# Expert output path in the MoE loop for experts with two token tiles: split-half staging buffers, scatter banks, and the semaphores between ScalarE, TensorE and VectorE

A Trainium2 kernel in raw Bass, reviewed for correctness before it was run.

## The reference

~~~python
import math
import jax
import jax.numpy as jnp
from jax import lax
import numpy as np
D_MODEL = 1024
BATCH = 1
SEQ = 256
DEPTH = 2
CHUNK = 64
Q_BLOCK = 128
HEAD_DIM = 64
ROPE_THETA = 10000.0
EPS = 1e-6
A_HEADS = 4
A_VDIM = 2 * HEAD_DIM
B_HEADS = 8
C_CHANNELS = 512
CONV_WIDTH = 31
D_HEADS = 8
LEFT_CHUNKS = 8
BAND_CHUNKS = LEFT_CHUNKS + 1
BAND = BAND_CHUNKS * CHUNK
MAX_REL = 128
D_FF = 2816
N_EXPERTS = 8
TOP_K = 2
D_FF_EXPERT = 3584
N_PAIR = DEPTH // 2
A_QK = A_HEADS * 2 * HEAD_DIM
A_V = A_HEADS * A_VDIM
B_W = B_HEADS * HEAD_DIM
D_W = D_HEADS * HEAD_DIM
EVEN_SPLITS = (A_QK, A_QK, A_V, B_W, B_W, B_W)
ODD_SPLITS = (C_CHANNELS, C_CHANNELS, D_W, D_W, D_W)
EVEN_IN = sum(EVEN_SPLITS)
ODD_IN = sum(ODD_SPLITS)
EVEN_MIX = A_V + B_W
ODD_MIX = C_CHANNELS + D_W
kernel_name = 'hybrid_streaming_diff_stickbreak_conformer_moe'
def _split(a, widths):
    cuts = [int(c) for c in np.cumsum(widths)[:-1]]
    return jnp.split(a, cuts, axis=-1)
def rmsnorm(x, g):
    xf = x.astype(jnp.float32)
    y = xf * lax.rsqrt(jnp.mean(xf * xf, axis=-1, keepdims=True) + EPS)
    return (y * g.astype(jnp.float32)).astype(x.dtype)
def layernorm(x, g, b):
    xf = x.astype(jnp.float32)
    mu = jnp.mean(xf, axis=-1, keepdims=True)
    xc = xf - mu
    var = jnp.mean(xc * xc, axis=-1, keepdims=True)
    return (xc * lax.rsqrt(var + EPS) * g.astype(jnp.float32) + b.astype(jnp.float32)).astype(x.dtype)
def rope(x):
    s, d = x.shape[1], x.shape[-1]
    half = d // 2
    inv_freq = ROPE_THETA ** (-jnp.arange(half, dtype=jnp.float32) * 2.0 / d)
    ang = jnp.arange(s, dtype=jnp.float32)[:, None] * inv_freq[None, :]
    cos = jnp.cos(ang)[None, :, None, :]
    sin = jnp.sin(ang)[None, :, None, :]
    xf = x.astype(jnp.float32)
    x1, x2 = xf[..., :half], xf[..., half:]
    return jnp.concatenate([x1 * cos - x2 * sin, x2 * cos + x1 * sin], axis=-1).astype(x.dtype)
def _block_split(a):
    b, s = a.shape[:2]
    return a.reshape(b, s // Q_BLOCK, Q_BLOCK, *a.shape[2:]).swapaxes(0, 1)
def _block_merge(a):
    nb, b, qb = a.shape[:3]
    return a.swapaxes(0, 1).reshape(b, nb * qb, *a.shape[3:])
def diff_attention(q, k, v, lam):
    b, s = q.shape[:2]
    scale = HEAD_DIM ** -0.5
    key_chunk = jnp.arange(s) // CHUNK
    def block(args):
        qb, start = args
        q_chunk = (start + jnp.arange(Q_BLOCK)) // CHUNK
        mask = key_chunk[None, :] <= q_chunk[:, None]
        scores = jnp.einsum('bqhd,bkhd->bhqk', qb, k, preferred_element_type=jnp.float32) * scale
        p = jax.nn.softmax(jnp.where(mask, scores, -jnp.inf), axis=-1)
        p = p.reshape(b, A_HEADS, 2, Q_BLOCK, s)
        p_diff = p[:, :, 0] - lam * p[:, :, 1]
        return jnp.einsum('bhqk,bkhd->bqhd', p_diff, v).astype(v.dtype)
    starts = jnp.arange(s // Q_BLOCK) * Q_BLOCK
    return _block_merge(lax.map(block, (_block_split(q), starts)))
def stick_breaking(q, k, v):
    b, s = q.shape[:2]
    scale = HEAD_DIM ** -0.5
    key_pos = jnp.arange(s)
    def block(args):
        qb, start = args
        q_pos = start + jnp.arange(Q_BLOCK)
        mask = key_pos[None, :] < q_pos[:, None]
        z = jnp.einsum('bqhd,bkhd->bhqk', qb, k, preferred_element_type=jnp.float32) * scale
        log_1m_beta = jnp.where(mask, jax.nn.log_sigmoid(-z), 0.0)
        rev = lax.cumsum(log_1m_beta, axis=3, reverse=True)
        after = jnp.pad(rev[..., 1:], ((0, 0), (0, 0), (0, 0), (0, 1)))
        weights = jnp.where(mask, jnp.exp(jax.nn.log_sigmoid(z) + after), 0.0)
        return jnp.einsum('bhqk,bkhd->bqhd', weights, v).astype(v.dtype)
    starts = jnp.arange(s // Q_BLOCK) * Q_BLOCK
    return _block_merge(lax.map(block, (_block_split(q), starts)))
def _rel_index():
    iq = np.arange(CHUNK)[:, None]
    key_off = np.arange(BAND)[None, :] - LEFT_CHUNKS * CHUNK
    return np.clip(iq - key_off, -MAX_REL, MAX_REL) + MAX_REL
def chunk_rel_attention(q, k, v, rel_table):
    b, s, h, dh = q.shape
    nc = s // CHUNK
    def band(a):
        a = a.reshape(b, nc, CHUNK, h, dh)
        a = jnp.pad(a, ((0, 0), (LEFT_CHUNKS, 0), (0, 0), (0, 0), (0, 0)))
        return jnp.stack([a[:, i:i + nc] for i in range(BAND_CHUNKS)], axis=2).reshape(b, nc, BAND, h, dh)
    k_band, v_band = band(k), band(v)
    qc = q.reshape(b, nc, CHUNK, h, dh)
    scores = jnp.einsum('bcqhd,bckhd->bhcqk', qc, k_band, preferred_element_type=jnp.float32) * (dh ** -0.5)
    bias = rel_table.astype(jnp.float32)[:, _rel_index()]
    scores = scores + bias[None, :, None]
    key_chunk = jnp.arange(nc)[:, None] - LEFT_CHUNKS + (jnp.arange(BAND) // CHUNK)[None, :]
    valid = (key_chunk >= 0)[:, None, :]
    p = jax.nn.softmax(jnp.where(valid, scores, -jnp.inf), axis=-1)
    out = jnp.einsum('bhcqk,bckhd->bcqhd', p, v_band)
    return out.reshape(b, s, h, dh).astype(q.dtype)
def even_mixer(h, w_in, lq1, lk1, lq2, lk2, subln_g, w_out, lambda_init):
    b, s, _ = h.shape
    qa, ka, va, qb, kb, vb = _split(h @ w_in, EVEN_SPLITS)
    qa = rope(qa.reshape(b, s, 2 * A_HEADS, HEAD_DIM))
    ka = rope(ka.reshape(b, s, 2 * A_HEADS, HEAD_DIM))
    va = va.reshape(b, s, A_HEADS, A_VDIM)
    f32 = jnp.float32
    lam = (jnp.exp(jnp.sum(lq1.astype(f32) * lk1.astype(f32)))
           - jnp.exp(jnp.sum(lq2.astype(f32) * lk2.astype(f32))) + lambda_init)
    oa = diff_attention(qa, ka, va, lam)
    oa = rmsnorm(oa, subln_g) * (1.0 - lambda_init)
    heads_b = lambda a: a.reshape(b, s, B_HEADS, HEAD_DIM)
    ob = stick_breaking(heads_b(qb), heads_b(kb), heads_b(vb))
    mixed = jnp.concatenate([oa.reshape(b, s, A_V), ob.reshape(b, s, B_W)], axis=-1)
    return mixed @ w_out
def odd_mixer(h, w_in, conv_w, conv_b, ln_g, ln_b, rel_table, w_out):
    b, s, _ = h.shape
    c_val, c_gate, qd, kd, vd = _split(h @ w_in, ODD_SPLITS)
    u = c_val * jax.nn.sigmoid(c_gate)
    c = lax.conv_general_dilated(
        u, conv_w.astype(u.dtype)[:, None, :], window_strides=(1,),
        padding=[(CONV_WIDTH - 1, 0)], dimension_numbers=('NWC', 'WIO', 'NWC'),
        feature_group_count=C_CHANNELS) + conv_b
    c = jax.nn.silu(layernorm(c, ln_g, ln_b))
    heads_d = lambda a: a.reshape(b, s, D_HEADS, HEAD_DIM)
    od = chunk_rel_attention(heads_d(qd), heads_d(kd), heads_d(vd), rel_table)
    mixed = jnp.concatenate([c, od.reshape(b, s, D_W)], axis=-1)
    return mixed @ w_out
def swiglu(h, w_gate, w_up, w_down):
    return (jax.nn.silu(h @ w_gate) * (h @ w_up)) @ w_down
def moe_swiglu(h, w_router, w_gate, w_up, w_down):
    b, s, d = h.shape
    t = h.reshape(b * s, d)
    logits = (t @ w_router).astype(jnp.float32)
    top_vals, top_idx = lax.top_k(logits, TOP_K)
    gates = jax.nn.softmax(top_vals, axis=-1)
    combine = jnp.sum(jax.nn.one_hot(top_idx, N_EXPERTS, dtype=jnp.float32) * gates[..., None], axis=1)
    combine = combine.astype(t.dtype)
    out = jnp.zeros_like(t)
    for e in range(N_EXPERTS):
        out = out + combine[:, e:e + 1] * swiglu(t, w_gate[e], w_up[e], w_down[e])
    return out.reshape(b, s, d)
def setup_inputs(seed: int = 0) -> dict:
    key = jax.random.key(seed)
    ks = iter(jax.random.split(key, 32))
    nrm = lambda shape, scale: jax.random.normal(next(ks), shape, jnp.float32) * scale
    gain = lambda shape: 1.0 + nrm(shape, 0.02)
    P = N_PAIR
    return {
        'x': nrm((BATCH, SEQ, D_MODEL), 1.0),
        'ev_norm_mix': gain((P, D_MODEL)),
        'ev_w_in': nrm((P, D_MODEL, EVEN_IN), D_MODEL ** -0.5),
        'ev_lambda_q1': nrm((P, HEAD_DIM), 0.1),
        'ev_lambda_k1': nrm((P, HEAD_DIM), 0.1),
        'ev_lambda_q2': nrm((P, HEAD_DIM), 0.1),
        'ev_lambda_k2': nrm((P, HEAD_DIM), 0.1),
        'ev_subln': gain((P, A_VDIM)),
        'ev_w_out': nrm((P, EVEN_MIX, D_MODEL), EVEN_MIX ** -0.5),
        'ev_norm_ffn': gain((P, D_MODEL)),
        'ev_ffn_gate': nrm((P, D_MODEL, D_FF), D_MODEL ** -0.5),
        'ev_ffn_up': nrm((P, D_MODEL, D_FF), D_MODEL ** -0.5),
        'ev_ffn_down': nrm((P, D_FF, D_MODEL), D_FF ** -0.5),
        'od_norm_mix': gain((P, D_MODEL)),
        'od_w_in': nrm((P, D_MODEL, ODD_IN), D_MODEL ** -0.5),
        'od_conv_w': nrm((P, CONV_WIDTH, C_CHANNELS), CONV_WIDTH ** -0.5),
        'od_conv_b': nrm((P, C_CHANNELS), 0.02),
        'od_conv_ln_g': gain((P, C_CHANNELS)),
        'od_conv_ln_b': nrm((P, C_CHANNELS), 0.02),
        'od_rel_bias': nrm((P, D_HEADS, 2 * MAX_REL + 1), 0.2),
        'od_w_out': nrm((P, ODD_MIX, D_MODEL), ODD_MIX ** -0.5),
        'od_norm_ffn': gain((P, D_MODEL)),
        'od_router': nrm((P, D_MODEL, N_EXPERTS), D_MODEL ** -0.5),
        'od_exp_gate': nrm((P, N_EXPERTS, D_MODEL, D_FF_EXPERT), D_MODEL ** -0.5),
        'od_exp_up': nrm((P, N_EXPERTS, D_MODEL, D_FF_EXPERT), D_MODEL ** -0.5),
        'od_exp_down': nrm((P, N_EXPERTS, D_FF_EXPERT, D_MODEL), D_FF_EXPERT ** -0.5),
        'final_norm': gain((D_MODEL,)),
    }
def reference(x, ev_norm_mix, ev_w_in, ev_lambda_q1, ev_lambda_k1, ev_lambda_q2, ev_lambda_k2,
              ev_subln, ev_w_out, ev_norm_ffn, ev_ffn_gate, ev_ffn_up, ev_ffn_down,
              od_norm_mix, od_w_in, od_conv_w, od_conv_b, od_conv_ln_g, od_conv_ln_b, od_rel_bias,
              od_w_out, od_norm_ffn, od_router, od_exp_gate, od_exp_up, od_exp_down, final_norm):
    for layer in range(DEPTH):
        i = layer // 2
        if layer % 2 == 0:
            lambda_init = 0.8 - 0.6 * math.exp(-0.3 * layer)
            x = x + even_mixer(rmsnorm(x, ev_norm_mix[i]), ev_w_in[i], ev_lambda_q1[i], ev_lambda_k1[i],
                               ev_lambda_q2[i], ev_lambda_k2[i], ev_subln[i], ev_w_out[i], lambda_init)
            x = x + swiglu(rmsnorm(x, ev_norm_ffn[i]), ev_ffn_gate[i], ev_ffn_up[i], ev_ffn_down[i])
        else:
            x = x + odd_mixer(rmsnorm(x, od_norm_mix[i]), od_w_in[i], od_conv_w[i], od_conv_b[i],
                              od_conv_ln_g[i], od_conv_ln_b[i], od_rel_bias[i], od_w_out[i])
            x = x + moe_swiglu(rmsnorm(x, od_norm_ffn[i]), od_router[i], od_exp_gate[i],
                               od_exp_up[i], od_exp_down[i])
    return rmsnorm(x, final_norm)
_drawn_inputs = setup_inputs
def setup_inputs(seed=0):
    import zlib
    import numpy as np
    out = dict(_drawn_inputs(seed))
    spreads = {}
    factors = {'ev_lambda_q2': 200.0,
     'od_conv_ln_g': 27.496,
     'od_conv_ln_b': 28.6,
     'final_norm': 21.896,
     'ev_subln': 3.483,
     'ev_norm_ffn': 2.814,
     'od_rel_bias': 16.579,
     'od_norm_mix': 6.865,
     'od_conv_b': 4.141,
     'od_norm_ffn': 8.0}
    for name, (base, spread) in spreads.items():
        noise = np.random.default_rng([zlib.crc32(name.encode()), seed]).standard_normal(out[name].shape)
        drawn = base * np.exp(spread * noise) if base else spread * noise
        out[name] = jnp.asarray(drawn.astype(out[name].dtype))
    for name, factor in factors.items():
        out[name] = (out[name] * factor).astype(out[name].dtype)
    return out
~~~

## The kernel before

This version passed the check below.

Parts that the change does not touch are left out, as marked.

~~~python
from contextlib import ExitStack
import numpy as np
import concourse.bass as bass
from concourse import mybir
ALU = mybir.AluOpType
ACT = mybir.ActivationFunctionType
AX = mybir.AxisListType.X
F32 = mybir.dt.float32
F32R = mybir.dt.float32r
I32 = mybir.dt.int32
U32 = mybir.dt.uint32
P = 128
SEQ = 256
T = SEQ // P
D = 1024
KD = D // P
C = 512
HD = 64
A_HEADS = 4
HEADS = 8
PLACED = [0, 2, 4, 6, 1, 3, 5, 7]
D_FF = 2816
E_FF = 3584
N_EXP = 8
TAPS = 31
CONV_C = 512
CHUNK = 64
MAX_REL = 128
REL = 2 * MAX_REL + 1
EPS = 1e-6
LAMBDA_INIT = 0.2
NEG = -1e30
TAP_CUT = (1, 3, 5, 8, 20, 26)
POOL_BLOCK, POOL_TAPS = 3, TAP_CUT[5]
RAW = 6
RING = 3
HALF = 2048
FFC = D_FF // C
EC = E_FF // C
G_IN = 0
G_OUT = G_IN + 12
G_FFN = G_OUT + 4
G_DOWN = G_FFN + 4 * FFC + 2
G_OIN = G_DOWN + D_FF // 256
G_OOUT = G_OIN + 10
G_MOE = G_OOUT + 4
JOB = 6 * EC
assert JOB % RAW == 0 and JOB % RING == 0 and G_MOE % RING == 0
MID = 4 * EC + 2
LEAD = 2
K_IDENT, K_IOTA, K_FOLD, K_IOTA8 = 0, P, 3 * P, 4 * P
K_KEPT = K_IOTA8 + 8
K_NTRI, K_NONES, K_DMASK, K_FLIP, K_ROW = (P * i for i in range(5))
K_COL = K_ROW + P
K_ROUND = K_COL + SEQ
K_LEXC, K_ONES = K_ROUND, K_ROUND + P
K_COS = K_ONES + P
K_SIN = K_COS + T * 32
K_ALL = K_SIN + T * 32
# ... lines 60 to 81 left out
def trunk(nc, w, out):
    ctx = ExitStack()
    with ctx:
        def sb(name, shape, dt=F32, at=ctx):
            return at.enter_context(nc.sbuf_tensor(name, shape, dt))
        def sem(name):
            return ctx.enter_context(nc.semaphore(name))
# ... lines 89 to 216 left out
        ps = ctx.enter_context(nc.psum_tensor("ps", [P, 8, C], F32))
        rel_dram = nc.dram_tensor("rel_scratch", (HEADS, 3 * P), F32, kind="Internal")
# ... lines 219 to 222 left out
        S = {n: sem(n) for n in (
# ... lines 224 to 233 left out
        NORMS = 4
# ... lines 235 to 241 left out
        BLOCKS = [(0, 0), (0, 1), (1, 0), (1, 1)]
        TURN_BANK = [(4, 5, 6, 7), (4, 5, 6, 7), (2, 3, 4, 5), (4, 5, 6, 7)]
        JUNK = [e_junk[:], f_s[:].rearrange("p t c -> p (t c)"), o_junk[:], m_junk[:]]
        FULL = [e_full, f_full, o_full, m_full]
        HI = [e_hi, f_hi, o_hi]
        LO = [e_lo, f_lo, o_lo]
        X_SUM = [None, S["op_add"], S["f_add"], S["oo_add"]]
        def cols_view(ap, k=4):
            return ap.rearrange("p (k n) -> p k n", k=k)
        def cols_src(m, k0, kn, c0, cn_):
            return m.rearrange("(k p) n -> p k n", p=P)[:, k0:k0 + kn, c0:c0 + cn_]
        def rows_src(m, b0, bn):
            return m[b0 * P:(b0 + bn) * P, :].rearrange("(b p) n -> p b n", p=P)
        W_IN, W_OUT = w["ev_w_in"][0], w["ev_w_out"][0]
        W_G, W_U, W_D = w["ev_ffn_gate"][0], w["ev_ffn_up"][0], w["ev_ffn_down"][0]
        O_IN, O_OUT = w["od_w_in"][0], w["od_w_out"][0]
# ... lines 258 to 275 left out
        EG = w["od_exp_gate"][0].rearrange("e (k p) n -> p e k n", p=P)
        EU = w["od_exp_up"][0].rearrange("e (k p) n -> p e k n", p=P)
        ED = w["od_exp_down"][0].rearrange("e (b p) n -> p e b n", p=P)
# ... lines 279 to 328 left out
                    sp_.dma_start(router[:],
                                  w["od_router"][0].rearrange("(k p) e -> p k e", p=P)).then_inc(S["router_in"], 16)
            def load_rest(j, e, u0, u1):
                for u in range(u0, u1):
                    load_half(gm(j, u), (G_MOE + u) % RAW, *expert_src(e, u % JOB))
            with sp_.Fori(0, N_EXP - 1) as j:
                load_rest(j, j, RAW, JOB)
                load_rest(j, j + 1, JOB, JOB + RAW)
            load_rest(N_EXP - 1, N_EXP - 1, RAW, JOB)
            sp_.wait_ge(S["ga_mm"], 4 * N_EXP)
            sp_.dma_start(h_all[:, 0, :], w["final_norm"].rearrange("(a d) -> a d", a=1).broadcast_to([P, D])).then_inc(S["fin_in"], 16)
            for s in range(RAW):
                n_loads = (G_MOE + N_EXP * JOB - 1 - s) // RAW + 1
                sp_.wait_ge(raw_in[s], 16 * n_loads)
            for t in range(T):
                sp_.wait_ge(S["final_ok"], t + 1)
                sp_.dma_start(out[0, t * P:(t + 1) * P, :], fin_x[:, t, :]).then_inc(S["out_st"], 16)
            sp_.wait_ge(S["out_st"], 16 * T)
        def conv_start(eng, blocks, done):
            eng.wait_ge(S["u_ev"], T)
            eng.wait_ge(S["uz"], 1)
            for b in blocks:
                eng.tensor_scalar(cv[:, b, :], uT[:, b, 0:SEQ], conv[:, b, 0:1], conv[:, b, TAPS:TAPS + 1],
                                  ALU.mult, ALU.add).then_inc(done, 1)
        Z_BANK = (6, 0, 2)
        A_TURN = (4, 5, 4)
        A_OUT = (5, 4)
        def z_of(i):
            return ps[:, Z_BANK[i]:Z_BANK[i] + 2, :].rearrange("p b c -> p (b c)")
        def place(n, r):
            return ((2, 6)[r % 2], 0) if n == 2 else ((4, 6)[r // 2], r % 2 * (C // 2))
        TILE_OF = lambda n, r: r // 2 if n == 2 else 0
        COL_OF = lambda n, r: r % 2 * C + (0 if n == 2 else r // 2 * (C // 2))
        WIDE = lambda n: n * (C // 2)
        def by_tiles(eng, many, body):
            with eng.If(many > 0):
                body(2)
            with eng.Else():
                body(1)
        def by_form(eng, many, body):
            with eng.If(many > 1):
                body(2, False)
            with eng.Else():
                by_tiles(eng, many, lambda n: body(n, n == 2))
        def many_of(eng, e):
            return eng.value_load(over_i[0:1, bass.ds(e, 1)], min_val=0, max_val=2)
        H = P // 2
        LAST = N_EXP - 1
        def is_(j, e):
            return isinstance(j, int) and j == e
        def each_expert(eng, body):
            with eng.Fori(0, LAST) as j:
                body(j, False)
            body(LAST, True)
        @block.scalar
        def _(act):
            chain = [0]
            def link(ins):
                chain[0] += 1
                ins.then_inc(S["act_chain"], 1)
                act.wait_ge(S["act_chain"], chain[0])
            def hi(g, s, landed):
                act.wait_ge(raw_in[s], landed)
                if not isinstance(g, int) or g >= RING:
                    act.wait_ge(pe_half, g - (RING - 1))
                r = (s % RING)
                act.copy(whi[:, r, :], raw[:, s, :]).then_inc(hi_done, 1)
            def hi_static(g):
                hi(g, g % RAW, 16 * (g // RAW + 1))
# ... lines 398 to 405 left out
            def norm_hi(n, bs=range(2 * T)):
                for b in bs:
                    act.wait_ge(n_full[n], b + 1)
                    h, t = BLOCKS[b]
                    act.copy(HI[n][:, 4 * h:4 * h + 4, t * P:(t + 1) * P],
                             FULL[n][:, b, :].rearrange("p (k s) -> p k s", k=4)).then_inc(n_hi[n], 1)
            act.wait_ge(S["eps_set"], 1)
            act.copy(std[:, NORMS, 0:1], eps[:])
            norm_hi(0)
            for g in range(RING):
                hi_static(g)
            norm_std(0)
            act.wait_ge(S["cst2_in"], 16)
            act.copy(cst_r[:], cst[:, 0:K_ROUND]).then_inc(S["cr_a"], 1)
            act.copy(ident_r[:], ident).then_inc(S["cr_b"], 1)
            for g in range(G_IN, G_OUT):
                hi_static(g + RING)
# ... lines 423 to 448 left out
            def a_turned(i):
                act.wait_ge(S["a_tr"], i + 1)
                act.copy(pdT[:, i * C:(i + 1) * C], ps[:, A_TURN[i], :]).then_inc(S["a_tev"], 1)
            b_exp(0)
            a_turned(0)
# ... lines 454 to 460 left out
            for t in range(T):
                act.wait_ge(S["a_pv"], t + 1)
                act.copy(mixed[:, t, 0:C], ps[:, A_OUT[t], :]).then_inc(S["a_oev"], 1)
            for i in range(3):
                act.wait_ge(S["b_sp"], i + 1)
                act.copy(sp_hi[:, i, :], sp[:, i, :]).then_inc(S["b_sph"], 1)
            act.wait_ge(S["a_msq"], 1)
            act.activation(a_sd[:], a_ms[:], ACT.Sqrt, bias=eps[:], scale=1.0 / P).then_inc(S["a_sqrt"], 1)
# ... lines 469 to 479 left out
            for t in range(T):
                act.wait_ge(S["b_pv"], t + 1)
                act.copy(mixed[:, t, C:D], ps[:, 6 + t, :]).then_inc(S["b_ev"], 1)
            mixed_hi(1)
            for g in range(G_OUT, G_FFN - 1):
# ... lines 485 to 514 left out
            for g in range(G_OIN, G_OOUT):
                hi_static(g + RING)
                if g == G_OOUT - 3:
                    act.wait_ge(S["bias_m"], 1)
                    act.copy(bias_hi[:], bias[:]).then_inc(S["bias_h"], 1)
                if (g - G_OIN) % 2:
                    n = (g - G_OIN) // 2
# ... lines 522 to 542 left out
            for i in range(6):
                act.wait_ge(S["o_tr"], i + 1)
                act.copy(poT[:, i * C:(i + 1) * C], ps[:, i, :]).then_inc(S["o_tev"], 1)
            act.wait_ge(S["ct_bn"], T)
            act.activation(bsd[:], bn2[:, :, 1], ACT.Sqrt, bias=eps[:]).then_inc(S["ct_sd"], 1)
# ... lines 548 to 552 left out
            act.wait_ge(S["c_act"], 4)
            act.copy(o_hi[:, 0:4, :], cv[:]).then_inc(S["c_hi"], 1)
            for t in range(T):
                act.wait_ge(S["od_tr"], t + 1)
# ... lines 557 to 568 left out
            def gather_hi(i, n):
                for r in range(4):
                    act.wait_ge(S["ga_mm"], 4 * i + (r + 1 if n == 2 else 4))
                    if r >= 2:
                        act.wait_ge(S["ga_lo"], 4 * i + (r - 1))
                    c0 = 0 if n == 2 else r // 2 * SEQ
                    act.copy(g_hi[:, 2 * r:2 * r + 2, 0:n * P],
                             ps[:, 2 + r % 2, c0:c0 + 2 * n * P].rearrange("p (k s) -> p k s", k=2)).then_inc(S["ga_hi"], 1)
            def step(j, u, n, packed):
                if not is_(j, LAST) or u + RING < JOB:
                    hi(gm(j, u + RING), (G_MOE + u + RING) % RAW, 16 * (JOB // RAW) * j + 16 * ((G_MOE + u + RING) // RAW + 1))
                if u == 3:
                    act.wait_ge(S["pt_mm"], j + 1)
                    act.copy(put_r[:], ps[:, 6, :].rearrange("p (n t s) -> p n t s", n=2, t=T)).then_inc(S["pt_ev"], 1)
                c = u // 4 if u < 4 * EC else EC
                if u % 4 == 1 and c <= EC and u <= 4 * EC + 1:
                    if c or not is_(j, 0):
                        act.wait_ge(S["e_tr"], EC * j + c)
                    if c < EC:
                        act.wait_ge(pe_half, gm(j, u + 1))
                        if packed:
                            act.copy(e_a[:, 1, :], ps[:, 1, :]).then_inc(S["e_raw"], 1)
                        else:
                            act.nop().then_inc(S["e_raw"], 1)
                        for t in range(n):
                            if packed and t:
                                act.wait_ge(S["e_fold"], EC * j + (c + 1))
                            last = act.activation(e_a[:, t, :], e_a[:, t, :] if packed and t else ps[:, t, :], ACT.Silu)
                        last.then_inc(S["e_silu"], 1)
                    if c:
                        b0 = 0 if c == EC else 4
                        for t in range(n):
                            last = act.copy(ea_hi[:, 4 * c - 4:4 * c, t * P:(t + 1) * P],
                                            ps[:, b0 + t, :].rearrange("p (k s) -> p k s", k=4))
                        last.then_inc(S["e_hi"], 1)
            def steps(j, us, n, packed):
                for u in us:
                    step(j, u, n, packed)
            def outputs_hi(j, n):
                for r in range(4):
                    t, c0, wd = TILE_OF(n, r), COL_OF(n, r), WIDE(n)
                    act.wait_ge(pe_half, gm(j, JOB))
                    if n == 2 and r >= 2:
                        act.wait_ge(S["sc_mm"], 8 * j + 2 * (r - 1))
                    if n == 1 and r >= 2:
                        act.wait_ge(S["y_lo_s"], 4 * j + (r - 1))
                    act.copy(y_hi[:, c0:c0 + wd], ps[:, (6, 4)[t] + c0 // C, c0 % C:c0 % C + wd]).then_inc(S["y_hi_s"], 1)
            act.wait_ge(S["route"], 1)
            many = many_of(act, 0)
            by_tiles(act, many, lambda n: gather_hi(0, n))
            by_form(act, many, lambda n, packed: steps(0, range(LEAD), n, packed))
            def expert(j, last):
                many = many_of(act, j)
                by_form(act, many, lambda n, packed: steps(j, range(LEAD, MID), n, packed))
                if not last:
                    many2 = many_of(act, j + 1)
                    by_tiles(act, many2, lambda n: gather_hi(j + 1, n))
                by_form(act, many, lambda n, packed: steps(j, range(MID, JOB), n, packed))
                by_tiles(act, many, lambda n: outputs_hi(j, n))
                if not last:
                    by_form(act, many2, lambda n, packed: steps(j + 1, range(LEAD), n, packed))
            each_expert(act, expert)
            norm_std(4)
        @block.vector
        def _(dve):
            chain = [0]
            def link(ins):
                chain[0] += 1
                ins.then_inc(S["dve_chain"], 1)
                dve.wait_ge(S["dve_chain"], chain[0])
            def lo(g, s):
                dve.wait_ge(hi_done, g + 1)
                r = s % RING
                dve.tensor_tensor(wlo[:, r, :], raw[:, s, :], whi[:, r, :].bitcast(F32),
                                  ALU.subtract).then_inc(lo_done, 1)
            def lo_static(g):
                lo(g, g % RAW)
# ... lines 646 to 664 left out
            def norm_lo(n, bs=range(2 * T)):
                for b in bs:
# ... lines 667 to 669 left out
                    dve.tensor_tensor(LO[n][:, 4 * h:4 * h + 4, tt], FULL[n][:, b, :].rearrange("p (k s) -> p k s", k=4),
                                      HI[n][:, 4 * h:4 * h + 4, tt].bitcast(F32), ALU.subtract).then_inc(n_lo[n], 1)
            dve.memset(eps[:], EPS).then_inc(S["eps_set"], 1)
            dve.wait_ge(S["gains_tr"], 1)
# ... lines 674 to 682 left out
            for i in range(2):
                if i:
                    dve.wait_ge(S["lam_sum"], i)
                dve.tensor_tensor_reduce(out=lam_j[:], in0=lam_in[:, 2 * i, :], in1=lam_in[:, 2 * i + 1, :],
                                         scale=1.0, scalar=0.0, op0=ALU.mult, op1=ALU.add,
                                         accum_out=lam_s[:, i:i + 1]).then_inc(S["lam_sum"], 1)
            def rope(part, t):
                v = proj[:, t, part * C:(part + 1) * C].rearrange("p (h a d) -> p h a d", a=2, d=HD // 2)
                a = rope_a[:].rearrange("p (h a d) -> p h a d", a=2, d=HD // 2)
                b = rope_b[:].rearrange("p (h a d) -> p h a d", a=2, d=HD // 2)
                cos = cst[:, K_COS + 32 * t:K_COS + 32 * (t + 1)].unsqueeze(1).broadcast_to([P, HEADS, 32])
                sin = cst[:, K_SIN + 32 * t:K_SIN + 32 * (t + 1)].unsqueeze(1).broadcast_to([P, HEADS, 32])
                dve.wait_ge(S["ip_ev"], T * part + t + 1)
                for i in range(2):
                    dve.tensor_tensor(a[:, :, i, :], v[:, :, i, :], cos, ALU.mult)
# ... lines 698 to 712 left out
            def a_max(t):
                dve.wait_ge(S["a_sc"], t + 1)
                src = ps[:, 0:2, :] if t == 0 else ps[:, 2:6, :]
                dve.tensor_reduce(a_nm[:, t, :], src.rearrange("p b (h k) -> p (b h) k", k=P * (t + 1)), AX, ALU.max,
                                  negate=True).then_inc(S["a_mx"], 1)
            def a_diff(t):
                n_k = P * (t + 1)
# ... lines 720 to 729 left out
                for h in range(A_HEADS):
                    dve.scalar_tensor_tensor(out=pd[:, offd + h * n_k:offd + (h + 1) * n_k], in0=p_of(h),
                                             scalar=a_r[:, t, h:h + 1], in1=p_of(A_HEADS + h),
                                             op0=ALU.mult, op1=ALU.subtract).then_inc(S["a_pd"], 1)
            a_max(0)
            dve.wait_ge(S["lam_exp"], 1)
# ... lines 736 to 744 left out
            for i in range(3):
                dve.wait_ge(S["b_sph"], i + 1)
                dve.tensor_tensor(sp_lo[:, i, :], sp[:, i, :], sp_hi[:, i, :].bitcast(F32),
                                  ALU.subtract).then_inc(S["b_spl"], 1)
            dve.wait_ge(S["sub_in"], 16)
            link(dve.tensor_scalar(subln[:], subln[:], 1.0 - LAMBDA_INIT, None, ALU.mult))
# ... lines 751 to 766 left out
            for b, (h, t) in enumerate(BLOCKS):
                dve.wait_ge(S["mx_hi"], b + 1)
                tt = slice(t * P, (t + 1) * P)
                dve.tensor_tensor(e_lo[:, 4 * h:4 * h + 4, tt], ps[:, 4 + b, :].rearrange("p (k s) -> p k s", k=4),
                                  e_hi[:, 4 * h:4 * h + 4, tt].bitcast(F32), ALU.subtract).then_inc(S["mx_lo"], 1)
            def residual(n, banks, done):
                for t in range(T):
# ... lines 774 to 790 left out
            def f_lo_evac(c):
                nb = min(4, D_FF // P - 4 * c)
                for t in range(T):
                    dve.wait_ge(S["f_hi"], T * c + t + 1)
                    dst = (slice(4 * c, 4 * c + nb), slice(t * P, (t + 1) * P))
                    dve.tensor_tensor(fa_lo[:, dst[0], dst[1]],
                                      ps[:, 4 + t, 0:nb * P].rearrange("p (k s) -> p k s", k=nb),
                                      fa_hi[:, dst[0], dst[1]].bitcast(F32), ALU.subtract).then_inc(S["f_lo"], 1)
            for g in range(G_FFN, G_OIN - 1):
                lo_static(g + RING)
# ... lines 801 to 805 left out
                if (q < 4 * FFC and q % 4 == 3) or q == 4 * FFC + 1:
# ... lines 807 to 810 left out
                    for t in range(T):
                        if c >= 1:
                            dve.wait_ge(S["f_tr"], T * (c - 1) + t + 1)
                        dve.scalar_tensor_tensor(out=f_a[:, t, 0:wd], in0=ps[:, 2 + t, 0:wd], scalar=rstd[:, 1, t:t + 1],
                                                 in1=f_s[:, t, 0:wd], op0=ALU.mult, op1=ALU.mult).then_inc(S["f_ufree"], 1)
                if q == 4 * FFC + 2:
                    f_lo_evac(FFC)
# ... lines 818 to 827 left out
            def o_max(t):
                dve.wait_ge(S["o_sc"], t + 1)
                src = ps[:, 0:2, :] if t == 0 else ps[:, 2:6, :]
                dve.tensor_reduce(o_nm[:, t, :], src.rearrange("p b (h k) -> p (b h) k", k=P * (t + 1)), AX, ALU.max,
                                  negate=True).then_inc(S["o_mx"], 1)
            def taps(k0, k1):
                n_b = 3 if k1 <= POOL_TAPS else 4
# ... lines 835 to 865 left out
            dve.wait_ge(S["bias_h"], 1)
            dve.tensor_tensor(bias_lo[:], bias[:], bias_hi[:].bitcast(F32), ALU.subtract).then_inc(S["bias_l"], 1)
            taps(TAP_CUT[3], TAP_CUT[4])
            o_max(0)
# ... lines 870 to 879 left out
            for t in range(T):
                dve.tensor_scalar(cn[:, t, :], ps[:, 6 + t, :], bn2[:, t, 0:1], brs[:, t:t + 1],
                                  ALU.subtract, ALU.mult).then_inc(S["cn_done"], 1)
            lo_static(G_OOUT)
            dve.wait_ge(S["c_hi"], 1)
            dve.tensor_tensor(o_lo[:, 0:4, :], cv[:], o_hi[:, 0:4, :].bitcast(F32), ALU.subtract).then_inc(S["c_lo"], 1)
            dve.wait_ge(S["o_ex"], HEADS * T)
            link(dve.reciprocal(o_r[:], o_sum[:]))
# ... lines 888 to 896 left out
            for t in range(T):
                dve.wait_ge(S["od_hi"], t + 1)
                tt = slice(t * P, (t + 1) * P)
                dve.tensor_tensor(o_lo[:, 4:8, tt], ps[:, 6 + t, :].rearrange("p (k s) -> p k s", k=4),
                                  o_hi[:, 4:8, tt].bitcast(F32), ALU.subtract).then_inc(S["od_lo"], 1)
            lo_static(G_OOUT + 2)
            def gain_tokens(h):
# ... lines 904 to 919 left out
            link(dve.tensor_copy(topf[:], topi[:]))
            dve.tensor_tensor(gate[:, :, 0], top[:, :, 1], top[:, :, 0], ALU.subtract).then_inc(S["g_exp"], 1)
            iota8 = kept[:, K_IOTA8:K_IOTA8 + 8]
            for t in range(T):
# ... lines 924 to 952 left out
            def gather_lo(i, n, packed):
                for r in range(4):
                    dve.wait_ge(S["ga_hi"], 4 * i + (r + 1))
                    c0 = 0 if n == 2 else r // 2 * SEQ
                    rs = slice(2 * r, 2 * r + 2)
                    got = ps[:, 2 + r % 2, c0:c0 + 2 * n * P].rearrange("p (k s) -> p k s", k=2)
                    if packed:
                        copy2 = g_hi[:, rs, P + H:SEQ]
                        dve.tensor_tensor(copy2, got[:, :, P + H:SEQ], copy2.bitcast(F32), ALU.subtract)
                    n_lo_ = P if packed else n * P
                    dve.tensor_tensor(g_lo[:, rs, 0:n_lo_], got[:, :, 0:n_lo_], g_hi[:, rs, 0:n_lo_].bitcast(F32),
                                      ALU.subtract).then_inc(S["ga_lo"], 1)
            def step(j, u, n, packed):
                if not is_(j, LAST) or u + RING < JOB:
                    lo(gm(j, u + RING), (G_MOE + u + RING) % RAW)
                c = u // 4 if u < 4 * EC else EC
# ... lines 969 to 976 left out
                        dve.nop().then_inc(S["e_fold"], 1)
                if u % 4 == 1 and c and u <= 4 * EC + 1:
                    dve.wait_ge(S["e_hi"], EC * j + c)
                    b0 = 0 if c == EC else 4
                    blk = slice(4 * c - 4, 4 * c)
                    if packed:
                        src = ps[:, b0 + 1, :].rearrange("p (k s) -> p k s", k=4)[:, :, H:P]
                        copy2 = ea_hi[:, blk, P + H:SEQ]
                        dve.tensor_tensor(copy2, src, copy2.bitcast(F32), ALU.subtract)
                    for t in range(1 if packed else n):
                        tt = slice(t * P, (t + 1) * P)
                        last = dve.tensor_tensor(ea_lo[:, blk, tt], ps[:, b0 + t, :].rearrange("p (k s) -> p k s", k=4),
                                                 ea_hi[:, blk, tt].bitcast(F32), ALU.subtract)
                    last.then_inc(S["e_lo"], 1)
                if u < 4 * EC and u % 4 == 3:
                    dve.wait_ge(pe_half, gm(j, u + 1))
                    dve.wait_ge(S["e_silu"], EC * j + (c + 1))
                    for t in range(n):
                        last = dve.tensor_tensor(e_a[:, t, :], ps[:, 2 + t, :], e_a[:, t, :], ALU.mult)
                    last.then_inc(S["e_ufree"], 1)
                if u == 8 and not is_(j, LAST):
                    dve.wait_ge(S["pt_mm"], j + 1)
                    make_pick(j + 1)
            def steps(j, us, n, packed):
                for u in us:
                    step(j, u, n, packed)
            def outputs_lo(j, n):
                for r in range(4):
                    t, c0, wd = TILE_OF(n, r), COL_OF(n, r), WIDE(n)
                    dve.wait_ge(S["y_hi_s"], 4 * j + (r + 1))
                    dve.tensor_tensor(y_lo[:, c0:c0 + wd], ps[:, (6, 4)[t] + c0 // C, c0 % C:c0 % C + wd],
                                      y_hi[:, c0:c0 + wd].bitcast(F32), ALU.subtract).then_inc(S["y_lo_s"], 1)
                    if n == 2 and r >= 1:
                        add_piece(j, n, r - 1)
                if n == 2:
                    add_piece(j, n, 3)
            def add_piece(j, n, r):
                c0, wd = COL_OF(n, r), WIDE(n)
                for t in range(T):
                    dve.wait_ge(S["sc_mm"], 8 * j + (2 * r + t + 1 if n == 2 else 4 * (r // 2) + 4))
                    bank, b0 = place(n, r)
                    dve.scalar_tensor_tensor(out=x[:, t, c0:c0 + wd], in0=ps[:, bank + t, b0:b0 + wd],
                                             scalar=comb[:, t, bass.ds(j, 1)], in1=x[:, t, c0:c0 + wd],
                                             op0=ALU.mult, op1=ALU.add).then_inc(S["sc_add"], 1)
            dve.drain().then_inc(S["sc_add"], 1)
            make_pick(0)
            dve.drain().then_inc(S["route"], 1)
            dve.wait_ge(S["route"], 1)
            dve.wait_ge(S["g_exp"], 1 + T)
            link(dve.tensor_scalar(gate[:, :, 2], gate[:, :, 1], 1.0, None, ALU.add))
            link(dve.reciprocal(gate[:, :, 3], gate[:, :, 2]))
            link(dve.tensor_tensor(gate[:, :, 2], gate[:, :, 1], gate[:, :, 3], ALU.mult))
            for t in range(T):
                last = dve.tensor_scalar(comb[:, t, 0:N_EXP], hot[:, t, 0, :], gate[:, t, 3:4], None, ALU.mult)
            link(last)
            for t in range(T):
                last = dve.scalar_tensor_tensor(out=comb[:, t, 0:N_EXP], in0=hot[:, t, 1, :], scalar=gate[:, t, 2:3],
                                                in1=comb[:, t, 0:N_EXP], op0=ALU.mult, op1=ALU.add)
            link(last)
            many = many_of(dve, 0)
            by_form(dve, many, lambda n, packed: gather_lo(0, n, packed))
            by_form(dve, many, lambda n, packed: steps(0, range(LEAD), n, packed))
            def expert(j, last):
                many = many_of(dve, j)
                by_form(dve, many, lambda n, packed: steps(j, range(LEAD, MID), n, packed))
                if not last:
# ... lines 1043 to 1048 left out
                def add_rest(n):
                    if n == 2:
                        dve.nop()
                    for r in range(4 if n == 1 else 0):
                        add_piece(j, n, r)
                by_tiles(dve, many, add_rest)
            each_expert(dve, expert)
# ... lines 1056 to 1075 left out
        def _(pe):
            def mm3(dst, a_hi, a_lo, b_hi, b_lo, start, stop):
                pe.matmul(dst, a_hi, b_hi, start=start, stop=False)
                pe.matmul(dst, a_hi, b_lo, start=False, stop=False)
                return pe.matmul(dst, a_lo, b_hi, start=False, stop=stop)
            def product(dst, a_hi, a_lo, b_hi, b_lo, start, stop, packed):
                if not packed:
                    return mm3(dst, a_hi, a_lo, b_hi, b_lo, start, stop)
                pe.matmul(dst, a_hi, b_hi, start=start, stop=False)
                return pe.matmul(dst, a_hi, b_lo, start=False, stop=stop)
            def half_cols(g, r, a_hi, a_lo, k0, kn, banks, wd, start, stop, rows, packed=False,
                          between=None):
                pe.wait_ge(lo_done, g + 1)
# ... lines 1089 to 1095 left out
                last.then_inc(pe_half, 1)
            def half_rows(g, r, a_hi, a_lo, b0, banks, first, final, rows, packed=False):
                pe.wait_ge(lo_done, g + 1)
                bh, bl = cols_view(whi[:, r, :], 2), cols_view(wlo[:, r, :], 2)
# ... lines 1100 to 1107 left out
            BOTH = [slice(0, P), slice(P, SEQ)]
# ... lines 1109 to 1165 left out
            GROUPS = ((0, 0), (1, 1), (0, 1))
# ... lines 1167 to 1270 left out
            NV = D_FF // 256
# ... lines 1272 to 1306 left out
            OT = [(0, 0, 0), (0, 0, 4), (1, 0, 0), (1, 0, 4), (1, 1, 0), (1, 1, 4)]
# ... lines 1308 to 1354 left out
            pe.matmul(ps[:, 4, 0:N_EXP], ones, sel[:, 0, :], start=True, stop=False)
            pe.matmul(ps[:, 4, 0:N_EXP], ones, sel[:, 1, :], start=False, stop=True).then_inc(S["cnt_mm"], 1)
            def gather(i, n):
                pe.wait_ge(S["pk"], i + 1)
                for r in range(4):
                    if n == 2 and r >= 2:
                        pe.wait_ge(S["ga_lo"], 4 * i + (r - 1))
                    c0 = 0 if n == 2 else r // 2 * SEQ
                    for c in range(2):
                        for t in range(T):
                            last = pe.matmul(ps[:, 2 + r % 2, c0 + c * n * P:c0 + (c + 1) * n * P],
                                             h_all[:, t, (2 * r + c) * P:(2 * r + c + 1) * P], pick[:, t, 0:n * P],
                                             start=t == 0, stop=t == T - 1)
                    last.then_inc(S["ga_mm"], 1)
            def halves(j, us, n, packed):
                rows = [slice(t * P, (t + 1) * P) for t in range(n)]
                for u in us:
# ... lines 1372 to 1380 left out
                    else:
                        v = u - 4 * EC
                        pe.wait_ge(S["e_lo"], EC * j + (max(v // 2 + 1, EC - 1) if v == 0 else v // 2 + 1))
                        half_rows(g, r, ea_hi, ea_lo, 2 * v, ((6, 7), (4, 5)), v == 0, v == 2 * EC - 1, rows, packed)
                    if u == 3:
                        pe.wait_ge(S["sc_add"], 8 * j + 1)
                        for n_ in range(2):
                            for t in range(T):
                                last = pe.transpose(ps[:, 6, (n_ * T + t) * P:(n_ * T + t + 1) * P],
                                                    pick[:, t, n_ * P:(n_ + 1) * P], ident)
                        last.then_inc(S["pt_mm"], 1)
                    if u % 4 == 1 and (4 < u < 4 * EC or u == 4 * EC + 1):
                        c = min(c, EC)
                        pe.wait_ge(S["e_ufree"], EC * j + c)
                        if c > 1:
                            pe.wait_ge(S["e_lo"], EC * j + (c - 1))
                        for t in range(n):
                            for i in range(4):
                                dst = ps[:, (0 if c == EC else 4) + t, i * P:(i + 1) * P]
                                block_in = e_a[:, t, i * P:(i + 1) * P]
                                if packed and t:
                                    last = pe.matmul(dst, block_in, kept[:, K_FOLD:K_FOLD + P], start=True, stop=True)
                                else:
                                    last = pe.transpose(dst, block_in, ident)
                        last.then_inc(S["e_tr"], 1)
            def scatter(j, n):
                pe.wait_ge(S["pt_ev"], j + 1)
                for r in range(4):
                    tile, c0, wd = TILE_OF(n, r), COL_OF(n, r), WIDE(n)
                    bank, b0 = place(n, r)
                    pe.wait_ge(S["y_lo_s"], 4 * j + (4 if n == 1 and r >= 2 else 2 if n == 2 and r == 1 else r + 1))
                    if n == 2 and r >= 2:
                        pe.wait_ge(S["sc_add"], 8 * j + (2 * r - 1))
                    for t in range(T):
                        pe.matmul(ps[:, bank + t, b0:b0 + wd], put_r[:, tile, t, :], y_hi[:, c0:c0 + wd],
                                  start=True, stop=False)
                        pe.matmul(ps[:, bank + t, b0:b0 + wd], put_r[:, tile, t, :], y_lo[:, c0:c0 + wd],
                                  start=False, stop=True).then_inc(S["sc_mm"], 1)
                if n == 2:
                    pe.wait_ge(S["sc_add"], 8 * j + 9)
            pe.wait_ge(S["h_full"], T)
            pe.wait_ge(S["route"], 1)
            many = many_of(pe, 0)
            by_tiles(pe, many, lambda n: gather(0, n))
            pe.wait_ge(S["ga_lo"], 4)
            by_form(pe, many, lambda n, packed: halves(0, range(LEAD), n, packed))
            def expert(j, last):
                many = many_of(pe, j)
                by_form(pe, many, lambda n, packed: halves(j, range(LEAD, MID), n, packed))
                if not last:
                    many2 = many_of(pe, j + 1)
                    pe.wait_ge(S["e_ufree"], EC * j + EC)
                    by_tiles(pe, many2, lambda n: gather(j + 1, n))
                by_form(pe, many, lambda n, packed: halves(j, range(MID, JOB), n, packed))
                if not last:
                    pe.wait_ge(S["ga_lo"], 4 * j + 8)
                    by_form(pe, many2, lambda n, packed: halves(j + 1, range(LEAD), n, packed))
                by_tiles(pe, many, lambda n: scatter(j, n))
            each_expert(pe, expert)
_INS = ['x', 'ev_norm_mix', 'ev_w_in', 'ev_lambda_q1', 'ev_lambda_k1', 'ev_lambda_q2', 'ev_lambda_k2',
        'ev_subln', 'ev_w_out', 'ev_norm_ffn', 'ev_ffn_gate', 'ev_ffn_up', 'ev_ffn_down',
        'od_norm_mix', 'od_w_in', 'od_conv_w', 'od_conv_b', 'od_conv_ln_g', 'od_conv_ln_b', 'od_rel_bias',
        'od_w_out', 'od_norm_ffn', 'od_router', 'od_exp_gate', 'od_exp_up', 'od_exp_down', 'final_norm']
def kernel(**inputs):
    import numpy as _np
    import concourse.bacc as _bacc
    from concourse import mybir as _mybir
    from concourse.bass_utils import run_bass_kernel_spmd as _run
    nc = _bacc.Bacc("TRN2", target_bir_lowering=False, num_devices=1)
    arrays, aps = {}, {}
    for name in _INS + ["cst"]:
        a = constants() if name == "cst" else _np.ascontiguousarray(inputs[name])
        arrays[f"in_{name}_dram"] = a
        aps[name] = nc.dram_tensor(f"in_{name}_dram", a.shape, _mybir.dt.from_np(a.dtype), kind="ExternalInput").ap()
    out = nc.dram_tensor("out_0_dram", (1, SEQ, D), _mybir.dt.float32, kind="ExternalOutput").ap()
    trunk(nc, aps, out)
    r = _run(nc, [arrays], core_ids=[0])
    return r.results[0]["out_0_dram"]
~~~

## The change

For an expert with two token tiles, each tile's hi/lo output halves get their own storage. Tile 0 keeps `y_hi`/`y_lo`, and tile 1 borrows the first four blocks of `ea_hi`/`ea_lo`, which are idle once the down projection has ended. ScalarE and VectorE can then evacuate all four output pieces without waiting for the scatter. The scatter gains banks 4–5 as a third pair, and TensorE goes on to the next expert once banks 2–3 have been read instead of after the last add. The one-tile path is meant to stay as it was.

~~~diff
--- before.py
+++ after.py
@@ -355,9 +355,13 @@
         A_OUT = (5, 4)
         def z_of(i):
             return ps[:, Z_BANK[i]:Z_BANK[i] + 2, :].rearrange("p b c -> p (b c)")
         def place(n, r):
-            return ((2, 6)[r % 2], 0) if n == 2 else ((4, 6)[r // 2], r % 2 * (C // 2))
+            return ((2, 6, 4, 6)[r], 0) if n == 2 else ((4, 6)[r // 2], r % 2 * (C // 2))
+        def out_piece(part, n, r):
+            flat = part[1][:, 0:D // SEQ, :].rearrange("p k s -> p (k s)") if TILE_OF(n, r) else part[0]
+            return flat[:, COL_OF(n, r):COL_OF(n, r) + WIDE(n)]
+        Y_HI, Y_LO = (y_hi, ea_hi), (y_lo, ea_lo)
         TILE_OF = lambda n, r: r // 2 if n == 2 else 0
         COL_OF = lambda n, r: r % 2 * C + (0 if n == 2 else r // 2 * (C // 2))
         WIDE = lambda n: n * (C // 2)
         def by_tiles(eng, many, body):
@@ -607,13 +611,11 @@
             def outputs_hi(j, n):
                 for r in range(4):
                     t, c0, wd = TILE_OF(n, r), COL_OF(n, r), WIDE(n)
                     act.wait_ge(pe_half, gm(j, JOB))
-                    if n == 2 and r >= 2:
-                        act.wait_ge(S["sc_mm"], 8 * j + 2 * (r - 1))
                     if n == 1 and r >= 2:
                         act.wait_ge(S["y_lo_s"], 4 * j + (r - 1))
-                    act.copy(y_hi[:, c0:c0 + wd], ps[:, (6, 4)[t] + c0 // C, c0 % C:c0 % C + wd]).then_inc(S["y_hi_s"], 1)
+                    act.copy(out_piece(Y_HI, n, r), ps[:, (6, 4)[t] + c0 // C, c0 % C:c0 % C + wd]).then_inc(S["y_hi_s"], 1)
             act.wait_ge(S["route"], 1)
             many = many_of(act, 0)
             by_tiles(act, many, lambda n: gather_hi(0, n))
             by_form(act, many, lambda n, packed: steps(0, range(LEAD), n, packed))
@@ -1003,14 +1005,12 @@
             def outputs_lo(j, n):
                 for r in range(4):
                     t, c0, wd = TILE_OF(n, r), COL_OF(n, r), WIDE(n)
                     dve.wait_ge(S["y_hi_s"], 4 * j + (r + 1))
-                    dve.tensor_tensor(y_lo[:, c0:c0 + wd], ps[:, (6, 4)[t] + c0 // C, c0 % C:c0 % C + wd],
-                                      y_hi[:, c0:c0 + wd].bitcast(F32), ALU.subtract).then_inc(S["y_lo_s"], 1)
-                    if n == 2 and r >= 1:
-                        add_piece(j, n, r - 1)
-                if n == 2:
-                    add_piece(j, n, 3)
+                    dve.tensor_tensor(out_piece(Y_LO, n, r), ps[:, (6, 4)[t] + c0 // C, c0 % C:c0 % C + wd],
+                                      out_piece(Y_HI, n, r).bitcast(F32), ALU.subtract).then_inc(S["y_lo_s"], 1)
+                for r in range(4 if n == 2 else 0):
+                    add_piece(j, n, r)
             def add_piece(j, n, r):
                 c0, wd = COL_OF(n, r), WIDE(n)
                 for t in range(T):
                     dve.wait_ge(S["sc_mm"], 8 * j + (2 * r + t + 1 if n == 2 else 4 * (r // 2) + 4))
@@ -1407,18 +1407,17 @@
                 pe.wait_ge(S["pt_ev"], j + 1)
                 for r in range(4):
                     tile, c0, wd = TILE_OF(n, r), COL_OF(n, r), WIDE(n)
                     bank, b0 = place(n, r)
-                    pe.wait_ge(S["y_lo_s"], 4 * j + (4 if n == 1 and r >= 2 else 2 if n == 2 and r == 1 else r + 1))
-                    if n == 2 and r >= 2:
-                        pe.wait_ge(S["sc_add"], 8 * j + (2 * r - 1))
+                    pe.wait_ge(S["y_lo_s"], 4 * j + (4 if n == 2 or r >= 2 else r + 1))
+                    if n == 2 and r == 3:
+                        pe.wait_ge(S["sc_add"], 8 * j + 5)
                     for t in range(T):
-                        pe.matmul(ps[:, bank + t, b0:b0 + wd], put_r[:, tile, t, :], y_hi[:, c0:c0 + wd],
-                                  start=True, stop=False)
-                        pe.matmul(ps[:, bank + t, b0:b0 + wd], put_r[:, tile, t, :], y_lo[:, c0:c0 + wd],
-                                  start=False, stop=True).then_inc(S["sc_mm"], 1)
+                        dst, put = ps[:, bank + t, b0:b0 + wd], put_r[:, tile, t, :]
+                        pe.matmul(dst, put, out_piece(Y_HI, n, r), start=True, stop=False)
+                        pe.matmul(dst, put, out_piece(Y_LO, n, r), start=False, stop=True).then_inc(S["sc_mm"], 1)
                 if n == 2:
-                    pe.wait_ge(S["sc_add"], 8 * j + 9)
+                    pe.wait_ge(S["sc_add"], 8 * j + 3)
             pe.wait_ge(S["h_full"], T)
             pe.wait_ge(S["route"], 1)
             many = many_of(pe, 0)
             by_tiles(pe, many, lambda n: gather(0, n))
~~~

## The check

The check is the build for the chip, then a run in the instruction-level simulator with its race detector on. The run must end, and the outputs must be finite and agree with the reference within bounds. The ways it can end:

A. it passes
B. a data race: two accesses to the same memory (SBUF, PSUM or DRAM) that nothing orders, a PSUM bank conflict among them
C. a semaphore race: a wait that different increments can meet, or an increment or clear that is not ordered with a wait and can change what the wait sees
D. deadlock or hang: instructions wait on each other for ever, whether the build finds the cycle, the simulator stops, or the run times out
E. NaN or inf turns up in an output or on the way
F. wrong values: finite, but they differ from the reference by more than the check allows
G. a read of memory that was never written or still holds another tile's data, or an access out of bounds
H. the build refuses the kernel: no space, an operand or instruction that the hardware rules do not allow, or a check of the builder such as low-precision accumulation
I. the chip stops the program with an error

## The review, before the run

**Counts.** `sc_add` starts at 1 from the `dve.drain()` and gains 8 per expert. After piece r it stands at 8j+1+2(r+1), so 8j+3, 8j+5, 8j+7, 8j+9. `sc_mm` gains one per (r, t), 8 per expert. `y_hi_s` and `y_lo_s` gain 4 each. All the new thresholds can be reached.

**PSUM banks, n == 2.**
- Pieces go to banks 2/3, 6/7, 4/5, 6/7. The scatter waits for `y_lo_s` at 4j+4, so every output in 6/7 and 4/5 has been read first.
- r=3 reuses 6/7 after `sc_add` 8j+5, when piece 1 has been read.
- The last wait, 8j+3, frees 2/3 for the next expert's up projection at u=2.
- Bank 6 at u=3 is guarded by `sc_add` 8(j+1)+1 = 8j+9. Banks 4/5 are next written at u=5, after that wait.
- ScalarE and VectorE evacuate different banks for each r, and `y_hi_s` orders the pair. Safe.

**Borrowed `ea_hi`/`ea_lo`.**
- `outputs_hi` waits for `pe_half` at `gm(j, JOB)`, so all down-projection reads are over.
- The next write is at u=5 of the next expert, behind `e_tr`, which TensorE posts after the scatter in its own order. VectorE's write to `ea_lo` follows `e_hi`. Safe.
- Blocks 0:4 by 256 flatten to 1024 contiguous columns. Both buffers are already used as split-matmul operands, so the dtypes fit.
- `out_piece` refers to lambdas defined below it, but it runs later.

**Deadlock.** ScalarE no longer waits for `sc_mm`. VectorE finishes all four subtracts before any add; of these, r=0 to r=2 of the scatter need only the subtracts, while r=3 and the last wait also need adds, but only those of pieces 0 and 1. The next expert's halves 0 and 1 use low parts that VectorE already made in the last `RING` steps of expert j. No cycle found.

**One-tile path.** The waits and places are unchanged. Its four pieces cover disjoint columns of `x`.

**Residual `x`, n == 2: the doubtful place.** `COL_OF(2, r)` is 0, 512, 0, 512, with width 512. Pieces 0 and 2 therefore both read and write `x[:, t, 0:512]`, and pieces 1 and 3 both update `x[:, t, 512:1024]`. These are separate VectorE instructions of the form `in1=x[...]`, `out=x[...]`.

Before, the scatter of r=2 waited for `sc_add` 8j+3. Piece 2's wait for `sc_mm` therefore implied that piece 0 had completed. That wait looked like a bank guard but also ordered the accumulation.

Now r=2 has its own bank, and only r=3 keeps a wait. TensorE can post `sc_mm` 8j+5 straight after r=1, with only `y_lo_s` behind it, and `y_lo_s` precedes every add. VectorE's own waits before piece 2 are all on `sc_mm`. So no semaphore path runs from piece 0's write of `x[:, 0, 0:512]` to piece 2's read and write of the same bytes. Only VectorE program order remains.

Piece 3 is still covered, since r=3 waits for 8j+5.

Program order does not appear to count here. The kernel wraps dependent VectorE operations in `link`. It even waits on `lam_sum` before the second reduction overwrites the scratch `lam_j`. The Trainium skill's page "VectorE: DVE Perf Modes" likewise says that the pipeline drain does not make a same-engine read-after-write safe. It also reports that one intervening operation hid the hazard on silicon. Here three intervene, so values may well come out right while the detector still objects.

The path must execute, so some expert needs more than 128 tokens. The large convolution layernorm gain followed by silu gives tokens a shared component, so skewed routing is plausible.

**Numerics.** The split arithmetic and the order of the adds are the same.

**Least trusted:** `add_piece(j, 2, 2)` after `add_piece(j, 2, 0)`, with the r=2 wait on `sc_add` gone from `scatter`.

Chances: A 17%, B 75%, C 1%, D 2%, E 0.5%, F 2%, G 1%, H 1%, I 0.5%.

Forecast: B.

## The result

The version failed with a data race.

~~~text
RaceCondition: Single-core race (core 0)
READ(x) without proper synchronization with prior op WRITE(x) which is DVE instruction #721, but this READ is only synchronized with DVE instructions through #720.
Prior Instruction I-4595 : DVE TensorScalarPtr out=[dt.float32@x_set:[[2048, 128], [1, 512]]] in=[dt.float32@ps_set+1024:[[4096, 128], [1, 512]], dt.float32@comb_set:R[DVE_tmp_4596][[16, 128], [1, 1]], dt.float32@x_set:[[2048, 128], [1, 512]]] op0=AluOpType.mult reverse0=False op1=AluOpType.add reverse1=False apply_transpose=False is_tensor_scalar_addr=False is_scalar_tensor_tensor=True is_tensor_tensor_scan=False negate_second_output=False  update:S[sc_add]++1
Current Instruction I-4619 : DVE TensorScalarPtr wait:S[sc_mm]>=R[DVE_tmp_4616] out=[dt.float32@x_set:[[2048, 128], [1, 512]]] in=[dt.float32@ps_set+2048:[[4096, 128], [1, 512]], dt.float32@comb_set:R[DVE_tmp_4596][[16, 128], [1, 1]], dt.float32@x_set:[[2048, 128], [1, 512]]] op0=AluOpType.mult reverse0=False op1=AluOpType.add reverse1=False apply_transpose=False is_tensor_scalar_addr=False is_scalar_tensor_tensor=True is_tensor_tensor_scan=False negate_second_output=False  update:S[sc_add]++1
~~~

## The repair

A later version passed the same check. Against the failing version:

~~~diff
--- before.py
+++ after.py
@@ -1008,18 +1008,20 @@
                     dve.wait_ge(S["y_hi_s"], 4 * j + (r + 1))
                     dve.tensor_tensor(out_piece(Y_LO, n, r), ps[:, (6, 4)[t] + c0 // C, c0 % C:c0 % C + wd],
                                       out_piece(Y_HI, n, r).bitcast(F32), ALU.subtract).then_inc(S["y_lo_s"], 1)
                 for r in range(4 if n == 2 else 0):
                     add_piece(j, n, r)
             def add_piece(j, n, r):
                 c0, wd = COL_OF(n, r), WIDE(n)
                 for t in range(T):
                     dve.wait_ge(S["sc_mm"], 8 * j + (2 * r + t + 1 if n == 2 else 4 * (r // 2) + 4))
+                    if n == 2 and r >= 2:
+                        dve.wait_ge(S["sc_add"], 8 * j + (2 * r + t - 2))
                     bank, b0 = place(n, r)
                     dve.scalar_tensor_tensor(out=x[:, t, c0:c0 + wd], in0=ps[:, bank + t, b0:b0 + wd],
                                              scalar=comb[:, t, bass.ds(j, 1)], in1=x[:, t, c0:c0 + wd],
                                              op0=ALU.mult, op1=ALU.add).then_inc(S["sc_add"], 1)
             dve.drain().then_inc(S["sc_add"], 1)
             make_pick(0)
             dve.drain().then_inc(S["route"], 1)
             dve.wait_ge(S["route"], 1)
             dve.wait_ge(S["g_exp"], 1 + T)
~~~

## Why

**The fault.** For a two-tile expert, `COL_OF(2, r)` gives 0, 512, 0, 512 with `WIDE(2)` = 512. Pieces 0 and 2 of `add_piece` therefore both accumulate into `x[:, t, 0:512]`, through `in1=x[...]` and `out=x[...]`. Piece 2 must not read those bytes before piece 0 has written them.

**The tool's addresses.** A PSUM bank holds 512 fp32 values per partition. `ps_set+1024` is bank 2, which `place` gives to piece 0 at t=0. `ps_set+2048` is bank 4, which it gives to piece 2 at t=0. Both instructions name `x_set` with no offset and 512 columns. The `comb_set` operand is indexed through a register, so this is the `Fori` body and not the last expert, whose j is a Python integer. The message does not give the trip.

**Why nothing ordered them.**
- Before the change, TensorE held back r=2 with `pe.wait_ge(S["sc_add"], 8 * j + (2 * r - 1))`, which is 8j+3. The base is 8j+1, so that value means both halves of piece 0 are complete. VectorE's later wait on `sc_mm` for piece 2 inherited this.
- The change gives r=2 banks 4/5 and keeps, inside the scatter's loop, only the `sc_add` wait under `if n == 2 and r == 3:`, with 8j+5. For r=2, TensorE now waits on `y_lo_s` at 4j+4 and on no add of this expert.
- In `outputs_lo` the four subtracts now all precede the adds, so `y_lo_s` at 4j+4 says nothing about any add of this expert.

VectorE waits for `sc_mm` 8j+5 before piece 2 at t=0. That value leads back to the fourth subtract and no further. Piece 0 at t=0 is the next compute instruction in the code. This fits "only synchronized with DVE instructions through #720" against a write at #721, though the message does not say which instruction #720 is.

**The repair.** `dve.wait_ge(S["sc_add"], 8 * j + (2 * r + t - 2))` makes VectorE wait on its own increments when `n == 2 and r >= 2`:

| Piece | Wait | Completion it means |
|---|---|---|
| r=2, t=0 | 8j+2 | piece 0, t=0 |
| r=2, t=1 | 8j+3 | piece 0, t=1 |
| r=3, t=0 | 8j+4 | piece 1, t=0 |
| r=3, t=1 | 8j+5 | piece 1, t=1 |

Each threshold names the earlier update of the same slice of `x`. This cures the fault: it is a real wait on the writer's completion. The increments it needs come from earlier VectorE instructions, so it adds no cycle. The two r=3 waits were already implied, because TensorE holds r=3 for 8j+5. They do no harm.

The new bank map and the storage borrowed in `ea_hi`/`ea_lo` are unchanged in the passing version, so they were not at fault.

**Not settled.** The old interleaving also placed piece 0's adds before the third subtract, whose `y_lo_s` count TensorE awaited for r=2. Whether the detector would have accepted that path alone is not run. Restoring TensorE's 8j+3 wait for r=2 should also cure it (not run), but r=2's matmuls would then wait for piece 0's adds again.

## On a chip

Probably little harm, but the code would rest on no guarantee: the Trainium skill's page "VectorE: DVE Perf Modes" says a same-engine read-after-write without a semaphore can return stale data, and that one intervening VectorE instruction removed the effect where it was measured. Here three adds stand between the write and the read, so a stale read of `x`, which would lose piece 0's contribution, looks unlikely. No chip run of this kernel is shown.

## The review in hindsight

The forecast was right in letter and place. The deciding step was to put numbers into `COL_OF`, find that pieces 0 and 2 share `x[:, t, 0:512]`, and then ask what the deleted `sc_add` wait had ordered besides the bank. The review followed `sc_mm` 8j+5 back to `y_lo_s` and saw that no add lies on that path. The tool reports exactly this pair, bank 2 against bank 4.

It also settled the question on which the letter turned, whether same-engine program order counts. It took the answer from the kernel's own habits, `link` and the `lam_sum` wait, and from the skill page. It separated the detector's objection from the likely values, which kept F low.

It stopped short in one place. It credited the earlier ordering to the `sc_add` wait alone. It noted that `y_lo_s` now precedes every add, but not that the old interleaving put piece 0's adds before the third subtract, a second possible path that the same change removed.

## What to carry to other kernels

When a change gives an accumulating step its own bank and drops the wait that guarded the old one, list everything that wait ordered, including the destination in SBUF. Work out the destination slices with numbers: two updates of the same SBUF columns by VectorE still need a completion wait or an explicit drain between them, because program order did not satisfy the detector here. Moving work from before a semaphore's increment to after it also changes what that count proves, so follow each remaining wait back to the last instruction it really covers.
